# A change to a kernel

A Trainium2 kernel in raw Bass. Each change is traced through the code before it is run; then its result is given, and at the end why.

## The inputs

From the reference program:

~~~python
D_MODEL = 1024
BATCH = 1
SEQ = 1024
DEPTH = 1
DEC_BATCH = 8
DEC_SEQ = 4
PAST_LEN = 8192
PAGE_SIZE = 128
S5_WIDTH = D_MODEL // 4
S5_GROUP = 16
S5_GROUPS = S5_WIDTH // S5_GROUP
S5_STATE = 64
S5_DT_MIN = 1e-3
S5_DT_MAX = 1e-1
RW_WIDTH = D_MODEL // 2
RW_HEAD = 64
RW_HEADS = RW_WIDTH // RW_HEAD
RW_DECAY_LORA = 32
RW_AAA_LORA = 32
RW_GATE_LORA = 64
RW_COLS = 3 * RW_WIDTH + RW_DECAY_LORA + RW_AAA_LORA + RW_GATE_LORA
RW_SPLITS = (RW_WIDTH, 2 * RW_WIDTH, 3 * RW_WIDTH, 3 * RW_WIDTH + RW_DECAY_LORA,
             3 * RW_WIDTH + RW_DECAY_LORA + RW_AAA_LORA)
RW_GN_EPS = 1e-5 * RW_HEAD
HG_WIDTH = D_MODEL // 4
HG_HEAD = 64
HG_HEADS = HG_WIDTH // HG_HEAD
HG_CHUNK = 16
HG_GATE_FLOOR = 1e-30
N_BRANCH = 3
IN_COLS = S5_WIDTH + RW_COLS + 4 * HG_WIDTH + N_BRANCH * D_MODEL
D_FF = 256 * ((8 * D_MODEL // 3 + 255) // 256)
CONV_W = 3
RMS_EPS = 1e-6
F32 = jnp.float32
kernel_name = 'hybrid_s5_rwkv7_hgrn2_convffn_step'
~~~

The reference program's inputs, by name, type and shape:

~~~text
x_prompt: float32 [1, 1024, 1024]
x_sample: float32 [8, 4, 1024]
c_prompt: float32 [1, 1024]
c_sample: float32 [8, 1024]
state_s5: float32 [1, 8, 16, 64, 2]
state_rwkv_shift: float32 [1, 8, 1664]
state_rwkv: float32 [1, 8, 8, 64, 64]
state_hgrn: float32 [1, 8, 4, 64, 64]
state_ffn_conv: float32 [1, 8, 2, 5632]
w_ada: float32 [1, 1024, 6144]
b_ada: float32 [1, 6144]
g_mix: float32 [1, 1024]
g_ffn: float32 [1, 1024]
w_in: float32 [1, 1024, 6016]
s5_lambda_re: float32 [1, 16, 64]
s5_lambda_im: float32 [1, 16, 64]
s5_log_dt: float32 [1, 16]
s5_b_re: float32 [1, 16, 64, 16]
s5_b_im: float32 [1, 16, 64, 16]
s5_c_re: float32 [1, 16, 16, 64]
s5_c_im: float32 [1, 16, 16, 64]
s5_d: float32 [1, 256]
s5_w_glu: float32 [1, 256, 256]
s5_b_glu: float32 [1, 256]
rw_mu: float32 [1, 1664]
rw_w0: float32 [1, 512]
rw_w2: float32 [1, 32, 512]
rw_a0: float32 [1, 512]
rw_a2: float32 [1, 32, 512]
rw_g2: float32 [1, 64, 512]
rw_k_k: float32 [1, 512]
rw_k_a: float32 [1, 512]
rw_r_k: float32 [1, 8, 64]
rw_ln_w: float32 [1, 512]
rw_ln_b: float32 [1, 512]
hg_lb: float32 [1, 256]
hg_norm: float32 [1, 256]
w_lift_a: float32 [1, 256, 1024]
w_lift_b: float32 [1, 512, 1024]
w_lift_c: float32 [1, 256, 1024]
w_out: float32 [1, 1024, 1024]
w_up: float32 [1, 1024, 5632]
conv_w: float32 [1, 3, 5632]
conv_b: float32 [1, 5632]
w_down: float32 [1, 2816, 1024]
final_g: float32 [1024]
~~~

## The kernel

This version passes the check below. Parts that the changes do not touch are left out, as marked.

~~~python
import math
from contextlib import ExitStack
import concourse.bass as bass
from concourse import mybir
F32 = mybir.dt.float32
BF16 = mybir.dt.bfloat16
ALU = mybir.AluOpType
ACT = mybir.ActivationFunctionType
MUL, ADD, SUB, MAX = ALU.mult, ALU.add, ALU.subtract, ALU.max
P = 128
D = 1024
KT = D // P
TP = 1024
NS, LS = 8, 4
TS = NS * LS
T = TP + TS
# ... lines 17 to 19 left out
G, GW = 3, T // 3
NSEQ = 1 + NS
SW = 256
NJ = 8
# ... lines 24 to 26 left out
FF = 2816
FT = FF // P
# ... lines 29 to 32 left out
LEVELS = 6
# ... lines 34 to 36 left out
ROUND = 12582912.0
PI_SAFE = 3.1415925
# ... lines 39 to 45 stand in the diff
ROWS = (
    (("b_ada", 48), ("g_mix", 8), ("g_ffn", 8), ("final_g", 8), ("rw_mu", 13), ("rw_w0", 4), ("rw_a0", 4),
     ("rw_k_k", 4), ("rw_k_a", 4), ("rw_r_k", 4), ("rw_ln_w", 4), ("rw_ln_b", 4), ("hg_lb", 2), ("hg_norm", 2),
     ("s5_d", 2), ("s5_b_glu", 2)),
    (("s5_log_dt", 8), ("s5_lambda_re", 8), ("s5_lambda_im", 8), ("conv_b", 44), ("conv_w2", 44)),
# ... lines 51 to 56 left out
def weight_chunks():
    out = [("ada", c, 1) for c in range(4)]
    out += [("s5", 0, 2 * G), ("hg", 0, 4 * G), ("hg", 1, 4 * G)]
    for c in range(4):
        out += [("gate", c, 2 * G), ("ada", 4 + c, 1)]
    out += [("lora", 0, G)]
    for j in range(4):
        out += [("rkv", j, 3 * G), ("gate", 4 + j, 4 * G), ("ada", 8 + j, 1)]
# ... lines 65 to 71 stand in the diff
    ctx = ExitStack()
    def sb(name, shape, dt=F32):
        return ctx.enter_context(nc.sbuf_tensor(name, shape, dt))
    with ctx:
        XQ = 9
        hT = sb("hT", [P, KT, T])
# ... lines 78 to 103 left out
        def carve(off, *shape):
            n = math.prod(shape)
            assert off + n <= AR, (off, shape)
            a = arena[:, off:off + n]
            if len(shape) == 1:
                return a
            names = "abcde"[:len(shape)]
            return a.rearrange(f"p ({' '.join(names)}) -> p {' '.join(names)}", **dict(zip(names, shape)))
        ps = ctx.enter_context(nc.psum_tensor("ps", [P, 8, 512], F32))
        pb = [ps[:, i, :] for i in range(8)]
        sems = {}
        def sem(name):
            if name not in sems:
                sems[name] = ctx.enter_context(nc.semaphore(name))
            return sems[name]
        def par(name, j=0, n=1, lo=0, hi=P):
            for t, rows in enumerate(ROWS):
                at = 0
                for nm, k in rows:
                    if nm == name:
                        return PAR[lo:hi, t, at + j:at + j + n]
                    at += k
            raise KeyError(name)
# ... lines 127 to 131 left out
        xT = carve(0, KT, T)
# ... lines 133 to 172 left out
        Z = [carve(1065 * i, 1065) for i in range(4)]
# ... lines 174 to 177 left out
        Rc, Kc, C1, C2 = (carve(11940 + T * i, T) for i in range(4))
# ... lines 179 to 197 left out
        Lx = carve(23164, T)
        SR = C1[:, 0:512].rearrange("p (a b) -> p a b", a=8)
        SO = C1[:, 0:576].rearrange("p (a b) -> p a b", a=9)
        MG = carve(10496, KT, T)
        sg = carve(18944, 3, T)
# ... lines 203 to 213 stand in the diff
        sq3 = carve(21056, 2, T)
        chunks = weight_chunks()
        index = {(k, c): i for i, (k, c, _) in enumerate(chunks)}
        signals = [0]
        for _, _, n in chunks:
            signals.append(signals[-1] + n)
        w_in, w_up, w_down = I["w_in"][0], I["w_up"][0], I["w_down"][0]
        def wsrc(kind, c):
# ... lines 222 to 244 left out
            m0, q = c
            m1 = dict(HALVES)[m0]
            return [(0, m1 - m0, 256, w_down[P * m0:P * m1, 256 * q:256 * (q + 1)])]
        loads = []
# ... lines 249 to 252 left out
        def wslot(i, off, n, cols):
            return W[:, i % 2, off:off + n * cols].rearrange("p (k c) -> p k c", k=n)
        def gcol(g):
            return slice(g * GW, (g + 1) * GW)
# ... lines 257 to 259 left out
            return I["x_prompt"][0][P * i:P * (i + 1), :] if i < 8 else I["x_sample"].rearrange("n t d -> (n t) d")
        def xrow(i):
# ... lines 262 to 267 stand in the diff
        res_t = sb("res_t", [P, TS])
        ldt = sb("ldt", [NJ, 2])
# ... lines 270 to 286 left out
            return 8 * (c // 8) + 4 * (c % 2) + c % 8 // 2
        def vb(c, kind):
# ... lines 289 to 294 stand in the diff
        @block.sync
        def _(sp):
            n_small = [0]
            def small(dst, src):
                n_small[0] += 1
                sp.dma_start(dst, src).then_inc(sem("small_in"), 16)
# ... lines 301 to 304 left out
            sp.dma_start(crow[0:1, :], I["c_prompt"]).then_inc(sem("c_in"), 16)
            sp.dma_start(crow[1:NSEQ, :], I["c_sample"]).then_inc(sem("c_in"), 16)
            def weights(i):
                k, c, _ = chunks[i]
                if i >= 2:
                    sp.wait_ge(sem("gemm_done"), signals[i - 1])
                for off, n, cols, src in wsrc(k, c):
                    sp.dma_start(wslot(i, off, n, cols), src.rearrange("(k p) c -> p k c", p=P))\
                        .then_inc(sem(f"w_in{i % 2}"), 16)
            for i in range(4):
                sp.dma_start(xrow(i), xsrc(i)).then_inc(sem("x_in0"), 16)
            for i in range(2):
                weights(i)
            sp.wait_ge(sem("consts_ready"), 1)
            for t, rws in enumerate(ROWS):
                at = 0
                for nm, k in rws:
                    dst = rows[at:at + k, t, :]
                    if nm == "s5_log_dt":
                        sp.dma_start(ldt[:], I[nm][0].rearrange("(j g) -> j g", g=2)).then_inc(sem("ldt_in"), 16)
# ... lines 325 to 336 left out
            sp.wait_ge(sem("h_ready"), 1)
            for ri, nm in enumerate(("s5_b_re", "s5_b_im")):
                sp.dma_start(BRI[:, ri], I[nm][0].rearrange("(j g) p c -> (g p) j c", g=2)).then_inc(sem("s5_in"), 16)
            for ri, nm in enumerate(("s5_c_re", "s5_c_im")):
                src = I[nm][0].rearrange("(a g) c p -> (g c) a p", a=2)
                for dup in range(2):
                    sp.dma_start(CRI[:, ri, :, dup, :], src).then_inc(sem("s5_in"), 16)
            weights(index[("hg", 0)])
            weights(index[("hg", 1)])
            sp.wait_ge(sem("s5_set"), 4)
            sp.dma_start(wglu, I["s5_w_glu"][0].rearrange("(k p) c -> p k c", p=P)).then_inc(sem("s5_in"), 16)
            weights(index[("gate", 0)])
            sp.wait_ge(sem("y5_done"), NJ)
# ... lines 350 to 355 left out
            sp.wait_ge(sem("ada_done"), 8)
            sp.wait_ge(sem("hg_done"), 2)
            sp.wait_ge(sem("hg_stored"), 128)
            for lo, hi, nm in ((0, 32, "rw_w2"), (32, 64, "rw_a2"), (64, 128, "rw_g2")):
                sp.dma_start(Lw[lo:hi, :], I[nm][0]).then_inc(sem("lw_in"), 16)
            for j in range(4):
                if j:
                    weights(index[("rkv", j)])
                    sp.wait_ge(sem("rw_stored"), 64 * j)
# ... lines 365 to 371 left out
            sp.wait_ge(sem("rw_done"), 4)
            for i in range(2):
                load_x(i)
            for i in range(2, XQ):
                sp.wait_ge(sem("x_turned"), XQ + i - 1)
                load_x(i)
            for k in range(3):
                sp.wait_ge(sem(f"gate_saved{k}"), 16 * 24)
            for u in range(3 * KT):
# ... lines 381 to 389 stand in the diff
                        sp.wait_ge(sem("conv_turned"), n)
                    for b in range(2):
                        sp.dma_start(crw[0:16, 256 * b:256 * b + 256],
# ... lines 393 to 395 left out
        def _(pool):
            done = [0]
            def step(ins):
                done[0] += 1
                ins.then_inc(sem("pool_step"), 1)
                pool.wait_ge(sem("pool_step"), done[0])
# ... lines 402 to 417 left out
            for h in range(2):
# ... lines 419 to 432 left out
                for l in range(LEVELS):
                    B = 1 << l
# ... lines 435 to 463 left out
            for h in range(2):
                ct, st = prompt(j4(ctab, h)), prompt(j4(stab, h))
                A = [coarse[:, r, 4 * h:4 * h + 4, :].unsqueeze(3).to_broadcast([P, 4, 4, 64]) for r in range(2)]
                B = [fine[:, r, 4 * h:4 * h + 4, :].unsqueeze(2).to_broadcast([P, 4, 4, 64]) for r in range(2)]
# ... lines 468 to 480 left out
            def out(name, dst, src):
                stored[name] = stored.get(name, 0) + 16
                pool.dma_start(dst, src).then_inc(sem(name), 16)
# ... lines 484 to 508 left out
                    out("rw_stored", O["rw_s"][0][:, 2 * j + h].rearrange("n v k -> v n k"), SO[hp, 0:8, :])
# ... lines 510 to 516 stand in the diff
                    src = cvr[:, n % 2, 256 * b:256 * b + 256]
                    out(f"conv_stored{n % 2}", O["cv_p"][0, 0][:, cs], src[0:2, :])
                    out(f"conv_stored{n % 2}", O["cv_s"][0][:, :, cs].rearrange("n r c -> (n r) c"), src[2:18, :])
            for i in range(XQ):
# ... lines 521 to 526 left out
        def _(pe):
            readers = {}
            last_read = {}
            def take(*banks):
                for b in banks:
                    if b in last_read:
                        pe.wait_ge(sem(last_read[b][0]), last_read[b][1])
            def give(name, *banks):
                readers[name] = readers.get(name, 0) + 1
                for b in banks:
                    last_read[b] = (name, readers[name])
            def mm(out, lhsT, rhs, start=True, stop=True):
                return nc.tensor.matmul(out, lhsT, rhs, start=start, stop=stop, skip_group_check=True)
# ... lines 540 to 542 left out
            ring = [0]
            def gemm(w, c0, nk, rhs, reader):
                for g in range(G):
                    b = ring[0] % 6
                    ring[0] += 1
                    take(b)
                    for k in range(nk):
                        m = mm(pb[b][:, 0:GW], w[:, k, c0:c0 + P], rhs(k)[:, gcol(g)], k == 0, k == nk - 1)
                    m.then_inc(sem("gemm_done"), 1)
                    give(reader, b)
            def arrived(i):
                pe.wait_ge(sem(f"w_in{i % 2}"), loads[i])
# ... lines 555 to 559 left out
                w8 = wslot(index[("gate", c)], 0, 8, P * gate_tiles(c)[1])
# ... lines 561 to 564 left out
                    m.then_inc(sem("gemm_done"), 1)
# ... lines 566 to 572 left out
            def turn_x(base, beside=()):
                for i in range(XQ):
# ... lines 575 to 577 left out
                    if base:
                        pe.wait_ge(sem(f"x_in{i % 2}"), 16 * (i // 2 + 5 + i % 2))
                        src = xr[0:n, i % 2, :]
                    else:
                        pe.wait_ge(sem("xn_ready"), i + 1)
                        src = xrow(i)
# ... lines 584 to 602 left out
                m.then_inc(sem("gemm_done"), 1)
                give("ada_ev", b)
            def ada_cols(c, b):
                pe.wait_ge(sem("ada_ev"), c + 1)
                row = adaT[:, c % 2, :] if c < 4 else adaT2[:, c % 2, :] if c < 8 else adaT3
                at = 4 * c if c < 4 else 0
# ... lines 609 to 648 left out
            pe.wait_ge(sem("h_ready"), 1)
# ... lines 650 to 806 left out
            def gate(*ns):
# ... lines 808 to 849 left out
            for j in range(4):
# ... lines 851 to 968 left out
                last = LEVELS - 1
# ... lines 970 to 977 left out
                m.then_inc(sem("wy_done"), 1)
# ... lines 979 to 990 left out
                for s in range(2):
                    if s:
                        gates_part(4 + j, 7, 2, 4)
                    pe.wait_ge(sem("zt_ev"), level_at(j, last, s))
# ... lines 995 to 998 left out
                    if s:
                        m.then_inc(sem("wy_done"), 1)
                        give("wy_ev", 0, 1)
                    else:
                        take(2, 3)
# ... lines 1004 to 1010 stand in the diff
                    for c, par_, i, hp, sd in both(s):
# ... lines 1012 to 1149 left out
            for n in range(KT):
# ... lines 1151 to 1153 left out
                for br, (off, nk, y0) in enumerate(((0, 2, 0), (1024, 4, 2), (3072, 2, 6))):
# ... lines 1155 to 1161 left out
                    m.then_inc(sem("gemm_done"), 1)
                    give("lift_ev", b, b + 1, b + 2)
            pe.wait_ge(sem("mg_ready"), KT)
            for c in range(2):
                i = index[("out", c)]
                arrived(i)
                for q in range(4):
                    gemm(wslot(i, 0, 8, 512), P * q, 8, lambda k: MG[:, k, :], "res_ev")
# ... lines 1170 to 1206 stand in the diff
                    b = 2 * (i % 3) + half
                    take(b)
                    for q in range(4):
                        k = 4 * half + q
                        m = turn(pb[b][0:n, P * q:P * (q + 1)], hT[:, k, P * i:P * i + n])
# ... lines 1212 to 1214 left out
        def _(act):
            done = [0]
            def step(ins):
                done[0] += 1
                ins.then_inc(sem("act_step"), 1)
                act.wait_ge(sem("act_step"), done[0])
            def copy(out, in_):
                return nc.scalar.activation(out, in_, ACT.Copy)
# ... lines 1223 to 1226 left out
            copy(cs32[:, :, 0:NSEQ], csT[:, :, :]).then_inc(sem("cs_ready"), 1)
            def evac_x(base, beside=()):
                for i in range(XQ):
# ... lines 1230 to 1232 left out
                    for half in range(2):
                        b = 2 * (i % 3) + half
                        act.wait_ge(sem("x_half" if half == 0 else "x_turned"), XQ * base + i + 1)
                        copy((xT if base else hT)[:, 4 * half:4 * half + 4, P * i:P * i + n],
                             pb[b][:, :].rearrange("p (q t) -> p q t", q=4)[:, :, 0:n]).then_inc(sem("x_ev"), 1)
# ... lines 1238 to 1244 left out
                act.wait_ge(sem("gemm_done"), signals[index[("ada", c)] + 1])
# ... lines 1246 to 1288 left out
            act.wait_ge(sem("x_ev"), 2 * XQ)
# ... lines 1290 to 1292 left out
            ring = [0]
# ... lines 1294 to 1298 left out
                    act.wait_ge(sem("gemm_done"), count + g + 1)
# ... lines 1300 to 1313 left out
            base = signals[index[("s5", 0)]]
            act.wait_ge(sem("h_ready"), 1)
            for t in range(2):
                z_evac(compact(U5[:, t, :]), ACT.Copy, base + G * t)
            base = signals[index[("hg", 0)]]
            def y5_gelu(half):
                for j in range(4 * half, 4 * half + 4):
                    act.wait_ge(sem("y5_done"), j + 1)
                    q, src = slice(32 * (j % 4), 32 * (j % 4) + 32), pb[6 + (2 * NJ + j + 1) % 2]
# ... lines 1323 to 1343 left out
                act.wait_ge(sem("gemm_done"), signals[index[("gate", c)]] + n + 1)
# ... lines 1345 to 1352 left out
            def gate(*ns):
# ... lines 1354 to 1363 left out
            for t in range(2):
# ... lines 1365 to 1374 left out
                nc.scalar.activation(HK, wide(0)[:, 0:T], ACT.Square).then_inc(sem("hsq_ready"), 1)
# ... lines 1376 to 1392 left out
            T1, T2, T3 = (z[:, 0:T] for z in Z[1:])
            for j in range(4):
                if j:
                    act.wait_ge(sem("rw_done"), j)
                for q in range(3):
                    z_evac(zplace(Z[1 + q]), ACT.Copy, signals[index[("rkv", j)]] + G * q)
                if j == 0:
                    act.wait_ge(sem("lora_mixed"), 2)
                    copy(cs32b[:, :, 0:NSEQ], csT[:, :, :]).then_inc(sem("cs_ready"), 1)
# ... lines 1402 to 1415 stand in the diff
                nc.scalar.activation(T1, T1, ACT.Exp, scale=-C_DECAY).then_inc(sem("decays"), 1)
                for n in range(2):
# ... lines 1418 to 1424 left out
                for bt in range(2):
                    act.wait_ge(sem("tk_done"), 6 * j + 2 + bt)
                    copy(VB[:, bt].rearrange("p a b c t -> p (a b c t)"),
                         ps[:, 2 * bt:2 * bt + 2, :].rearrange("p b t -> p (b t)")).then_inc(sem("tk_ev"), 1)
                eight = lambda x, s: x[:, 8 * s:8 * s + 8, :].rearrange("p (a c) t -> p a (c t)", a=2)
                for bt in range(2):
                    act.wait_ge(sem("tk_done"), 6 * j + 4 + bt)
                    copy(eight(XT, bt), ps[:, 2 * bt:2 * bt + 2, 0:256]).then_inc(sem("tk_ev"), 1)
                act.wait_ge(sem("tk_done"), 6 * (j + 1))
                copy(LTm[:].rearrange("p c t -> p (c t)"), ps[:, 4:6, :].rearrange("p b t -> p (b t)"))\
                    .then_inc(sem("tk_ev"), 1)
                for l in range(1, LEVELS):
                    for s in range(2):
# ... lines 1438 to 1450 stand in the diff
                save_gate(4 + j, 8, pb[6])
                save_gate(4 + j, 9, pb[7])
                act.wait_ge(sem("dec_done"), 7 * j + 1)
                copy(dT[:].rearrange("p a b -> p (a b)"), pb[0][:, 0:192]).then_inc(sem("dec_copied"), 1)
                act.wait_ge(sem("dec_done"), 7 * j + 4)
                copy(dYb, pb[5][:, 0:64]).then_inc(sem("dec_copied"), 1)
                act.wait_ge(sem("dec_done"), 7 * j + 5)
                copy(dLTm, pb[0][:, 0:64]).then_inc(sem("dec_copied"), 1)
# ... lines 1459 to 1463 left out
                nc.scalar.activation(C2, C1, ACT.Square).then_inc(sem("ysq_ready"), 1)
# ... lines 1465 to 1467 left out
                copy(SO[:, 0:8, :].rearrange("p a b -> p (a b)"), pb[7][:, :]).then_inc(sem("rw_rows"), 1)
                copy(SO[:, 8, :], pb[6][:, 0:64]).then_inc(sem("rw_rows"), 1)
            for b in range(4):
                act.wait_ge(sem("sh_turned"), b + 1)
                n = 512 if b < 3 else P
                copy(shrow2[0:NSEQ, 512 * b:512 * b + n], pb[b][0:NSEQ, 0:n]).then_inc(sem("sh_rows"), 1)
# ... lines 1474 to 1477 left out
            def rows_out(n):
                act.wait_ge(sem("cob_turned"), n + 1)
# ... lines 1480 to 1531 stand in the diff
                n = xrows(i)
                if i >= 2:
                    act.wait_ge(sem(f"y_stored{i % 2}"), 16 * (i // 2))
                for half in range(2):
                    act.wait_ge(sem("y_turned"), 2 * i + half + 1)
                    copy(yrow[0:n, i % 2, 512 * half:512 * half + 512], pb[2 * (i % 3) + half][0:n, :])\
                        .then_inc(sem("y_rows"), 1)
        @block.vector
        def _(dve):
            counts = {}
            v = nc.vector
            def step(ins, name="dve_step"):
                counts[name] = counts.get(name, 0) + 1
                ins.then_inc(sem(name), 1)
                dve.wait_ge(sem(name), counts[name])
# ... lines 1547 to 1549 left out
            dec4 = lambda x: x.rearrange("p (n t) -> p n t", t=LS)
            def tt(out, a, b, op):
                return v.tensor_tensor(out, a, b, op)
            def stt(out, a, s, b, op0, op1):
                return v.scalar_tensor_tensor(out=out, in0=a, scalar=s, in1=b, op0=op0, op1=op1)
            step(v.memset(xrs, 1.0))
            dve.wait_ge(sem("x_squared"), XQ)
# ... lines 1557 to 1618 left out
            dve.wait_ge(sem("x_ev"), 2 * XQ)
# ... lines 1620 to 1623 left out
            dve.wait_ge(sem("h_ready"), 1)
# ... lines 1625 to 1764 left out
            for q in range(4):
                dve.wait_ge(sem("s5_lturned"), q + 1)
                src = pb[6 + (3 * NJ + q + 1) % 2][0:NSEQ, :].rearrange("p (j c) -> p j c", c=P)
# ... lines 1768 to 1779 left out
            def levels(t):
# ... lines 1781 to 1784 left out
                for l in range(LEVELS):
                    n, r = (T if l < 2 else TP), 1 << l
                    pair = lambda x: x[:, 0:n].rearrange("p (b i r) -> p b i r", i=2, r=r)
# ... lines 1788 to 1806 left out
            def scaled(t):
# ... lines 1808 to 1813 left out
                for i in range(2):
                    half = slice(TP // 2 * i, TP // 2 * (i + 1))
# ... lines 1816 to 1867 left out
            T1, T2, T3 = (z[:, 0:T] for z in Z[1:])
            pc = lambda i: ARp[:, :, i, :]
            for j in range(4):
                if j:
                    dve.wait_ge(sem("rw_stored"), 64 * j)
                dve.wait_ge(sem("sin_ev"), j + 1)
                dve.wait_ge(sem("z_ev"), (11 + 3 * (j + 1)) * G)
# ... lines 1875 to 1884 stand in the diff
                step(v.tensor_scalar(kn, bank3(0), 1e-24, None, MAX), "sum_ev")
                root(4 + 2 * j)
                step(stt(T3, T3, 2.0 ** 15, Y[:, 2 + j, :], MUL, MUL))
                dve.wait_ge(sem("decays"), 3 * (j + 1))
                for o, a, b in zip(pads(pc(0)), chunked(T3), chunked(T1)):
# ... lines 1890 to 1916 left out
                last = LEVELS - 1
                for l in range(1, LEVELS):
                    for s in range(2):
                        if l < last:
                            dve.wait_ge(sem("zx_done"), 8 * j + 2 * (l - 1) + s + 1)
                            x = X[:].rearrange("p (a s c) t -> p s a (c t)", a=2, s=2)[:, s]
                            step(tt(x, ps[:, 2 * s:2 * s + 2, 256:512], x, ADD), "zx_ev")
# ... lines 1924 to 1930 stand in the diff
                        idS[:, :].unsqueeze(1).to_broadcast([P, 16, RCH]), ADD), "gm_ev")
                def carry(c):
# ... lines 1933 to 1987 left out
            for n in range(KT):
                for br in range(3):
                    u = 3 * n + br
                    dve.wait_ge(sem("gemm_done"), signals[index[("lift", 0)]] + u + 1)
# ... lines 1992 to 1998 left out
                        step(tt(MG[:, n, :], MG[:, n, :], gt, ADD), "sg_used")
                step(v.memset(flag[:], 0.0), "mg_ready")
# ... lines 2001 to 2014 stand in the diff
                            step(ins, "res_ev")
                            continue
# ... lines 2017 to 2061 stand in the diff
    I = dict(zip(_INS, args[:len(_INS)]))
    O = dict(zip(("y_p", "y_s", "s5_p", "sh_p", "rw_p", "hg_p", "cv_p", "s5_s", "sh_s", "rw_s", "hg_s", "cv_s"),
# ... lines 2064 to 2086 left out
    for i, (shape, dtype) in enumerate(_OUTS):
# ... lines 2088 to 2092 left out
~~~

## The check

Each version is built for the chip and then run in the instruction-level simulator with its race detector on. The run must end, and the outputs must be finite and agree with the reference within bounds. A version can fail by a data race, a semaphore race, a deadlock, NaN or inf, wrong values, a read of memory that it has not written, or a refusal by the build. The simulator fills memory that was never written with NaN and refuses most reads of bytes that still belong to an earlier tile.

## Change 1, to the kernel above

~~~diff
--- before.py
+++ after.py
@@ -39,7 +39,9 @@
 RMS_EPS = 1e-6
 GN_EPS = 1e-5 * 64
 RING_OUT = 10 * G + 8 + 4 * G + 13 * G
-RING_UP = RING_OUT + 8 * G
+HT = T // 2
+HG = HT // 2
+PRODUCTS = 7
 N_SMALL = 24
 HK0 = 4
 HALVES = ((0, 12), (12, 22))
@@ -65,7 +67,7 @@
     out += [("lift", c, 12) for c in range(2)]
     out += [("out", c, 4 * G) for c in range(2)]
     for m0, m1 in HALVES:
-        out += [("up", m, 4 * G) for m in range(m0, m1, 2)]
+        out += [("up", m, 2 * PRODUCTS) for m in range(m0, m1, 2)]
         out += [("down", (m0, c), 2 * G) for c in range(4)]
     return out
 def trunk(nc, I, O):
@@ -203,11 +205,18 @@
         shrow2 = carve(22464, RC)
         FFh = carve(10496, 12, T)
         Yf = Y[:, :, :].rearrange("p a b -> p (a b)")
-        UL = 2 + TP + 6 * NS
+        UL = 2 + T + 6 * NS
         Uab = [Yf[:, UL * i:UL * (i + 1)] for i in range(4)]
-        Cab = [Yf[:, 4 * UL + T * i:4 * UL + T * (i + 1)] for i in range(3)]
-        crw = Yf[:, 7464:7976]
-        cob = Yf[:, 7976:8048].rearrange("p (a b) -> p a b", a=4)
+        Cb = Yf[:, 4 * UL:4 * UL + T]
+        crw = Yf[:, 5480:5992]
+        cob = Yf[:, 5992:6064].rearrange("p (a b) -> p a b", a=4)
+        four = lambda a: a.rearrange("p (k c) -> p k c", k=4)
+        BT2, BT3, BT1 = carve(0, 4, HT), carve(2112, 4, HT), carve(4224, 4, HT)
+        B11, B12, B21, B22 = (hT[:, 4 * a:4 * a + 4, HT * b:HT * (b + 1)] for a in range(2) for b in range(2))
+        BT4 = B12
+        xring = carve(6336, 2, T)
+        S124 = [[four(carve(8448 + 512 * i, 512)) for i in range(3)],
+                [four(carve(9984, 512))] + [four(Yf[:, 6064 + 512 * i:6576 + 512 * i]) for i in range(2)]]
         cvr = carve(23168, 2, 512)
         yrow = carve(10496, 2, D)
         sq2, rstd2 = carve(18944, 2, T), carve(21056, T)
@@ -262,6 +271,7 @@
             return Y[0:P, i, 0:D] if i < 8 else xr[0:TS, 0, :]
         gst = Z[0][:, 0:T].rearrange("p (b t) -> p b t", b=3)
         gates = nc.dram_tensor("gates", [24, P, T], F32, kind="Internal").ap()
+        xres = nc.dram_tensor("xres", [KT, P, T], F32, kind="Internal").ap()
         fine = fine.rearrange("p (r j t) -> p r j t", r=2, j=NJ)
         coarse = coarse.rearrange("p (r j t) -> p r j t", r=2, j=NJ)
         ctab, stab, mtab = (Y[:, 2:8, :].rearrange("p a b -> p (a b)")[:, NJ * M * i:NJ * M * (i + 1)] for i in range(3))
@@ -289,6 +299,20 @@
             return VB[:, c // 8, c % 2, kind, c % 8 // 2, :]
         def col64(n):
             return slice(RCH * n, RCH * (n + 1))
+        def blocks(r):
+            w = wslot(index[("up", 2 * (r // 2))], 2048 * (r % 2), 8, 256)
+            return [w[:, 4 * b:4 * b + 4, P * a:P * (a + 1)] for a in range(2) for b in range(2)]
+        def product(r, x):
+            return signals[index[("up", 2 * (r // 2))]] + PRODUCTS * (r % 2) + x
+        def slots(r):
+            return [2 * ((x - r) % 3) for x in range(3)]
+        def in_two(x):
+            return x.rearrange("p (g t) -> p g t", g=2)
+        def corner(r, a, b):
+            u = Uab[2 * (r % 2) + a]
+            return in_two(u[:, 2 + HT * b:2 + HT * (b + 1)])
+        def dec_of(u):
+            return u[:, 2 + T:UL].rearrange("p (n t) -> p n t", t=LS + 2)
         def wide(b):
             return ps[:, b:b + 3, :].rearrange("p b t -> p (b t)")
         block = ctx.enter_context(nc.Block())
@@ -381,9 +405,26 @@
                 if u >= 3:
                     sp.wait_ge(sem("sg_used"), u - 2)
                 sp.dma_start(sg[:, u % 3, :], gates[KT * (u % 3) + u // 3]).then_inc(sem(f"sg_in{u % 3}"), 16)
+            def x_back(m):
+                if m >= 2:
+                    sp.wait_ge(sem(f"x_put{m % 2}"), 16 * (m // 2))
+                sp.dma_start(xring[:, m % 2, :], xres[m]).then_inc(sem(f"x_in{m % 2}"), 16)
             for i in range(index[("out", 0)], len(chunks)):
                 k, c, _ = chunks[i]
                 weights(i)
+                if k == "down" and c == (0, 0):
+                    sp.wait_ge(sem("x_moved"), 16 * KT)
+                    x_back(0)
+                    x_back(1)
+                elif k == "down" and c[0] == 0:
+                    for m in ((2,), (3, 4), (5, 6))[c[1] - 1]:
+                        x_back(m)
+                elif k == "up" and c == HALVES[1][0]:
+                    x_back(7)
+                elif k == "down" and c[1] == 1:
+                    for m in range(KT):
+                        sp.wait_ge(sem(f"x_put{m % 2}"), 64)
+                        sp.dma_start(xT[:, m, :], xres[m]).then_inc(sem(f"x_in{m % 2}"), 16)
                 if k == "up":
                     n = c // 2
                     if n:
@@ -510,7 +551,17 @@
             pool.wait_ge(sem("sh_rows"), 4)
             out("sh_stored", O["sh_p"].rearrange("l n c -> (l n) c"), shrow2[0:1, :])
             out("sh_stored", O["sh_s"].rearrange("l n c -> (l n) c"), shrow2[1:NSEQ, :])
+            for m in range(KT):
+                pool.wait_ge(sem("res_ev"), G * (m + 1))
+                out("x_moved", xres[m], xT[:, m, :])
+            pool.wait_ge(sem("h_ready"), 2)
+            pool.wait_ge(sem("x_moved"), 16 * KT)
+            pool.tensor_tensor(BT3, B22, B12, SUB).then_inc(sem("t3_ready"), 1)
             for n in range(FT // 2):
+                if n == HALVES[0][1] // 2 - 1:
+                    for m in range(KT):
+                        pool.wait_ge(sem("res_ev"), 8 * G + G * (m + 1))
+                        out(f"x_put{m % 2}", xres[m], xring[:, m % 2, :])
                 pool.wait_ge(sem("conv_rows"), n + 1)
                 for b in range(2):
                     cs = slice(FF * b + 2 * P * n, FF * b + 2 * P * (n + 1))
@@ -1004,7 +1055,7 @@
                         pe.wait_ge(sem("wy_ev"), 2 * j + 1)
                     for c, par_, i, hp, sd in both(s):
                         m = mm(pb[2 + par_][sd, col64(c // 2)], XT[hp, lane(c), :], W0[hp, pos(c), :])
-                m.then_inc(sem("u0_done"), 1)
+                m.then_inc(sem("wy_done"), 1)
                 give("u0_ev", 2, 3)
                 take(4, 5)
                 for s in range(2):
@@ -1170,37 +1221,73 @@
             norm(1)
             pe.wait_ge(sem("h_ready"), 2)
             def last_rows(n):
-                pe.wait_ge(sem("cob_ready"), n + 1)
+                pe.wait_ge(sem("cob_made"), 4 * (n + 1))
                 take(7)
                 for q in range(4):
                     m = turn(pb[7][0:18, P * q:P * (q + 1)], cob[:, q, :])
                 m.then_inc(sem("cob_turned"), 1)
                 give("conv_rows", 7)
+            def multiply(b, A, B, first=True, last=True):
+                for g in range(2):
+                    for k in range(4):
+                        m = mm(pb[b + g][:, 0:HG], A[:, k, :], B[:, k, HG * g:HG * (g + 1)], first and k == 0, last and k == 3)
+                m.then_inc(sem("gemm_done"), 1)
+            def pair(r):
+                A11, A12, A21, A22 = blocks(r)
+                S1, S2, S4 = S124[r % 2]
+                x, y, z = slots(r)
+                take(x, x + 1)
+                multiply(x, A11, B11, True, False)
+                take(y, y + 1)
+                pe.wait_ge(sem("s_sums"), 4 * r + 2)
+                if r == 0:
+                    pe.wait_ge(sem("h_ready"), 4)
+                multiply(y, S2, BT2)
+                pe.wait_ge(sem("p12_ev"), 2 * r + 1)
+                multiply(x, A12, B21, False, True)
+                take(z, z + 1)
+                pe.wait_ge(sem("s_sums"), 4 * r + 3)
+                if r == 0:
+                    pe.wait_ge(sem("t3_ready"), 1)
+                multiply(z, A21, BT3)
+                pe.wait_ge(sem("comb"), 5 * r + 1)
+                multiply(y, S1, BT1, True, False)
+                pe.wait_ge(sem("p12_ev"), 2 * r + 2)
+                if r == 0:
+                    pe.wait_ge(sem("h_ready"), 5)
+                multiply(x, A22, BT4)
+                pe.wait_ge(sem("s_sums"), 4 * r + 4)
+                pe.wait_ge(sem("comb"), 5 * r + 3)
+                multiply(y, S4, B22, False, True)
+                for b, at in ((x, 4), (y, 5), (z, 2)):
+                    last_read[b] = last_read[b + 1] = ("comb", 5 * r + at)
             for half, (m0, m1) in enumerate(HALVES):
                 for mt_ in range(m0, m1, 2):
                     n = mt_ // 2
+                    arrived(index[("up", mt_)])
+                    pair(2 * n)
+                    if n:
+                        last_rows(n - 1)
                     pe.wait_ge(sem("conv_in"), 32 * (n + 1))
                     take(6)
                     for q in range(4):
                         m = turn(pb[6][:, 16 * q:16 * q + 16], crw[0:16, P * q:P * (q + 1)])
                     m.then_inc(sem("conv_turned"), 1)
-                    give("cst_ev", 6)
-                    i = index[("up", mt_)]
-                    arrived(i)
-                    for q in range(2):
-                        for s in range(2):
-                            gemm(wslot(i, 2048 * s, 8, 256), P * q, 8, h, "u_in")
-                    if n:
-                        last_rows(n - 1)
-                pe.wait_ge(sem("ff_ready"), m1)
+                    last_read[6] = ("u_in", 4 * (n + 1))
+                    pair(2 * n + 1)
+                pe.wait_ge(sem("ff_ready"), m1 - 2)
                 for c in range(4):
                     i = index[("down", (m0, c))]
                     arrived(i)
                     for q in range(2):
-                        gemm(wslot(i, 0, m1 - m0, 256), P * q, m1 - m0, lambda k: FFh[:, k, :], "res_ev")
+                        def ff(k):
+                            if c == 0 and q == 0 and k >= m1 - m0 - 2:
+                                pe.wait_ge(sem("ff_ready"), m0 + k + 1)
+                            return FFh[:, k, :]
+                        gemm(wslot(i, 0, m1 - m0, 256), P * q, m1 - m0, ff, "res_ev")
             last_rows(FT // 2 - 1)
             norm(2)
-            pe.wait_ge(sem("h_ready"), 3)
+            pe.wait_ge(sem("h_ready"), 6)
             for i in range(XQ):
                 n = xrows(i)
                 for half in range(2):
@@ -1402,14 +1489,14 @@
                 act.wait_ge(sem("sin_done"), j + 1)
                 copy(Sin[:].rearrange("p a b -> p (a b)"), pb[6][:, :]).then_inc(sem("sin_ev"), 1)
                 copy(X[:, :, :], idS[:, :].unsqueeze(1).to_broadcast([P, 16, RCH])).then_inc(sem("x_unit"), 1)
-                act.wait_ge(sem("mixed"), 3 * (j + 1))
+                act.wait_ge(sem("mixed"), 5 * j + 3)
                 act.wait_ge(sem("sum_done"), 7 * j + 1)
                 nc.scalar.activation(three(T1), bank3(0), ACT.Sigmoid, bias=par("rw_w0", j)).then_inc(sem("lora_ev"), 1)
                 act.wait_ge(sem("sum_done"), 7 * j + 2)
                 nc.scalar.activation(three(T2), bank3(3), ACT.Sigmoid, bias=par("rw_a0", j)).then_inc(sem("lora_ev"), 1)
-                act.wait_ge(sem("kraw_ready"), j + 1)
+                act.wait_ge(sem("mixed"), 5 * j + 4)
                 nc.scalar.activation(Y[:, 2 + j, :], T3, ACT.Square).then_inc(sem("ksq_ready"), 1)
-                act.wait_ge(sem("cums_ready"), j + 1)
+                act.wait_ge(sem("mixed"), 5 * (j + 1))
                 nc.scalar.activation(C2, C1, ACT.Exp, scale=-C_DECAY).then_inc(sem("decays"), 1)
                 act.wait_ge(sem("decays"), 3 * j + 1)
                 nc.scalar.activation(C1, C1, ACT.Exp, scale=C_DECAY).then_inc(sem("decays"), 1)
@@ -1438,13 +1525,13 @@
                         act.wait_ge(sem("yy_done"), level_at(j, l, s))
                         copy(eight(Yb, s), ps[:, 2 * s:2 * s + 2, 0:256]).then_inc(sem("yy_ev"), 1)
                     if l == 1:
-                        act.wait_ge(sem("wy_done"), 2 * j + 1)
+                        act.wait_ge(sem("wy_done"), 3 * j + 1)
                         copy(W0[:].rearrange("p c t -> p (c t)"), ps[:, 6:8, :].rearrange("p b t -> p (b t)"))\
                             .then_inc(sem("wy_ev"), 1)
                     if l == 3:
                         save_gate(4 + j, 5, pb[7])
                 save_gate(4 + j, 6, pb[6])
-                act.wait_ge(sem("wy_done"), 2 * (j + 1))
+                act.wait_ge(sem("wy_done"), 3 * j + 2)
                 copy(YT[:].rearrange("p c t -> p (c t)"), ps[:, 0:2, :].rearrange("p b t -> p (b t)"))\
                     .then_inc(sem("wy_ev"), 1)
                 save_gate(4 + j, 7, pb[7])
@@ -1480,52 +1567,53 @@
                 if n >= 2:
                     act.wait_ge(sem(f"conv_stored{n % 2}"), 64 * (n // 2))
                 copy(cvr[0:18, n % 2, :], pb[7][0:18, :]).then_inc(sem("conv_rows"), 1)
+            def decode_rows(r):
+                n, s = r // 2, r % 2
+                act.wait_ge(sem("conv_turned"), n + 1)
+                act.wait_ge(sem("comb"), 5 * (r + 1))
+                for a in range(2):
+                    u = Uab[2 * s + a]
+                    src = 2 * s + a
+                    copy(dec_of(u)[:, :, 0:2], pb[6][:, 16 * src:16 * src + 16].rearrange("p (n r) -> p n r", r=2))
+                    copy(dec_of(u)[:, :, 2:], u[:, 2 + TP:2 + T].rearrange("p (n t) -> p n t", t=LS))\
+                        .then_inc(sem("u_in"), 1)
+                act.wait_ge(sem("u_in"), 2 * (r + 1))
+            def state_rows(r):
+                n, s = r // 2, r % 2
+                if n and not s:
+                    rows_out(n - 1)
+                for a in range(2):
+                    u = Uab[2 * s + a]
+                    src = 2 * s + a
+                    copy(cob[:, src, 0:2], u[:, TP:TP + 2])
+                    copy(cob[:, src, 2:18].rearrange("p (n r) -> p n r", r=2), dec_of(u)[:, :, 4:6])\
+                        .then_inc(sem("cob_made"), 1)
+                act.wait_ge(sem("cob_made"), 2 * (r + 1))
+            def gelu(p):
+                act.wait_ge(sem("conv_a"), p + 1)
+                f = FFh[:, p - (0 if p < HALVES[0][1] else HALVES[1][0]), :]
+                nc.scalar.activation(f, f, ACT.Gelu_apprx_tanh).then_inc(sem("gelu_done"), 1)
             act.wait_ge(sem("mg_ready"), KT + 1)
-            ring[0] = RING_UP
-            for mt_ in range(0, FT, 2):
-                n = mt_ // 2
-                half = 0 if mt_ < HALVES[0][1] else 1
-                if mt_ == HALVES[1][0]:
-                    ring[0] += 8 * G
-                act.wait_ge(sem("conv_turned"), n + 1)
-                for q in range(4):
-                    src = (q % 2) * 2 + q // 2
-                    if n:
-                        act.wait_ge(sem("u_used"), 4 * n + q - 3)
-                    u = Uab[q]
-                    dec = u[:, 2 + TP:UL].rearrange("p (n t) -> p n t", t=LS + 2)
-                    m = copy(dec[:, :, 0:2], pb[6][:, 16 * src:16 * src + 16].rearrange("p (n r) -> p n r", r=2))
-                    if q == 3:
-                        m.then_inc(sem("cst_ev"), 1)
-                    z0 = signals[index[("up", mt_)]] + G * q
-                    for g in range(G):
-                        b = ring[0] % 6
-                        ring[0] += 1
-                        act.wait_ge(sem("gemm_done"), z0 + g + 1)
-                        k = min(GW, TP - g * GW)
-                        m = copy(u[:, 2 + g * GW:2 + g * GW + k], pb[b][:, 0:k])
-                        if k < GW:
-                            m = copy(dec[:, :, 2:], pb[b][:, k:GW].rearrange("p (n t) -> p n t", t=LS))
-                        m.then_inc(sem("u_in"), 1)
-                    if q % 2:
-                        p = 2 * n + q // 2
-                        if p == HALVES[1][0]:
-                            act.wait_ge(sem("res_ev"), 16 * G)
-                        act.wait_ge(sem("conv_a"), p + 1)
-                        nc.scalar.activation(FFh[:, p - (0 if p < HALVES[0][1] else HALVES[1][0]), :], Cab[p % 2],
-                                             ACT.Gelu_apprx_tanh).then_inc(sem("gelu_done"), 1)
-                act.wait_ge(sem("u_in"), G * 4 * (n + 1))
-                if n:
-                    rows_out(n - 1)
-                    act.wait_ge(sem("cob_turned"), n)
-                for q in range(4):
-                    src = (q % 2) * 2 + q // 2
-                    u = Uab[q]
-                    dec = u[:, 2 + TP:UL].rearrange("p (n t) -> p n t", t=LS + 2)
-                    copy(cob[:, src, 0:2], u[:, TP:TP + 2])
-                    m = copy(cob[:, src, 2:18].rearrange("p (n r) -> p n r", r=2), dec[:, :, 4:6])
-                m.then_inc(sem("cob_ready"), 1)
-                act.wait_ge(sem("cob_ready"), n + 1)
+            for m0, m1 in HALVES:
+                for r in range(m0, m1):
+                    x, y, z = slots(r)
+                    turned = r > m0 and r % 2 == 1
+                    if r > m0:
+                        decode_rows(r - 1)
+                    act.wait_ge(sem("gemm_done"), product(r, 1))
+                    if r >= 2:
+                        act.wait_ge(sem("u_used"), 2 * (r - 1))
+                    copy(corner(r, 0, 1), ps[:, x:x + 2, 0:HG]).then_inc(sem("p12_ev"), 1)
+                    if r > m0:
+                        state_rows(r - 1)
+                    if turned:
+                        gelu(r - 1)
+                    act.wait_ge(sem("gemm_done"), product(r, 3))
+                    copy(corner(r, 0, 0), ps[:, x:x + 2, 0:HG]).then_inc(sem("p12_ev"), 1)
+                    if turned:
+                        gelu(r)
+                decode_rows(m1 - 1)
+                state_rows(m1 - 1)
             rows_out(FT // 2 - 1)
             norm(2)
             for i in range(XQ):
@@ -1875,10 +1963,10 @@
                 mix(Z[1], j, C1, flat(Rc), "mixed")
                 mix(Z[2], 4 + j, C1, flat(Kc), "mixed")
                 mix(Z[3], 8 + j, C1, pads(Vp), "mixed")
-                step(v.tensor_scalar(T3, Kc, par("rw_k_k", j), None, MUL), "kraw_ready")
+                step(v.tensor_scalar(T3, Kc, par("rw_k_k", j), None, MUL), "mixed")
                 dve.wait_ge(sem("lora_ev"), 2 * j + 1)
                 step(v.tensor_tensor_scan(C1, resets[:], T1, 0.0, MUL, ADD))
-                step(tt(T1, C1, T1, SUB), "cums_ready")
+                step(tt(T1, C1, T1, SUB), "mixed")
                 dve.wait_ge(sem("lora_ev"), 2 * j + 2)
                 dve.wait_ge(sem("sum_done"), 7 * j + 3)
                 kn = three(Y[:, 2 + j, :])
@@ -1924,7 +2012,7 @@
                         dve.wait_ge(sem("zt_done"), level_at(j, l, s))
                         xt = XT[:, 8 * s:8 * s + 8, :].rearrange("p c t -> p (c t)")
                         step(tt(xt, pb[4 + s], xt, ADD), "zt_ev")
-                dve.wait_ge(sem("u0_done"), j + 1)
+                dve.wait_ge(sem("wy_done"), 3 * (j + 1))
                 step(v.tensor_copy(U0[:].rearrange("p c t -> p (c t)"), ps[:, 2:4, :].rearrange("p b t -> p (b t)")), "u0_ev")
                 dve.wait_ge(sem("gm_done"), 3 * j + 1)
                 step(tt(Gm[:], ps[:, 0:2, :].rearrange("p b (c t) -> p (b c) t", t=RCH),
@@ -2001,14 +2089,17 @@
             dve.wait_ge(sem("mod_rest"), 8)
             scales(1)
             res = [RING_OUT]
-            def residual(base, gate, n_norm=None):
+            def residual(base, gate, n_norm=None, place=lambda m: xT[:, m, :], behind=None):
                 for m_ in range(KT):
+                    if m_ == KT - 1 and behind:
+                        behind()
+                    home = place(m_)
                     for g in range(G):
                         b = res[0] % 6
                         res[0] += 1
                         dve.wait_ge(sem("gemm_done"), base + G * m_ + g + 1)
                         n = min(GW, TP - g * GW)
-                        x = xT[:, m_, g * GW:g * GW + n]
+                        x = home[:, g * GW:g * GW + n]
                         gt = MOD[:, gate + m_, :]
                         ins = stt(x, pb[b][:, 0:n], gt[:, 0:1], x, MUL, ADD)
                         if n == GW:
@@ -2017,45 +2108,86 @@
                         step(ins)
                         d = dec4(res_t[:])
                         step(tt(d, dec4(pb[b][:, n:GW]), gt[:, 1:].unsqueeze(2).to_broadcast([P, NS, LS]), MUL))
-                        x = xT[:, m_, TP:T]
+                        x = home[:, TP:T]
                         step(tt(x, x, res_t[:], ADD), "res_ev")
                     if n_norm is not None:
                         squares(n_norm, m_)
             dve.wait_ge(sem("x_ev"), 4 * XQ)
-            residual(signals[index[("out", 0)]], 16, 1)
+            def sums(r, lo, hi):
+                i = index[("up", 2 * (r // 2))]
+                dve.wait_ge(sem(f"w_in{i % 2}"), loads[i])
+                A11, A12, A21, A22 = blocks(r)
+                S1, S2, S4 = S124[r % 2]
+                for o, a, b, op in ((S1, A21, A22, ADD), (S2, S1, A11, SUB), (A21, A11, A21, SUB), (S4, A12, S2, SUB))[lo:hi]:
+                    step(tt(o, a, b, op), "s_sums")
+            def conv(r, a):
+                s, p = r % 2, 2 * (r // 2) + a
+                u = Uab[2 * s + a]
+                f = FFh[:, p - (0 if p < HALVES[0][1] else HALVES[1][0]), :]
+                c = Cb if s else f
+                ch = FT * s + p
+                for o, src in ((c[:, 0:TP], [u[:, k:k + TP] for k in range(3)]),
+                               (dec4(c[:, TP:T]), [dec_of(u)[:, :, k:k + LS] for k in range(3)])):
+                    if len(o.shape) == 3:
+                        dve.wait_ge(sem("u_in"), 2 * r + a + 1)
+                    for k in range(3):
+                        wk = par(f"conv_w{k}", ch)
+                        if k == 0:
+                            ins = v.tensor_scalar(o, src[k], wk, par("conv_b", ch), MUL, ADD)
+                        else:
+                            ins = stt(o, src[k], wk, o, MUL, ADD)
+                        step(ins, "u_used" if k == 2 and len(o.shape) == 3 else "dve_step")
+                if s:
+                    dve.wait_ge(sem("gelu_done"), p + 1)
+                    step(tt(f, f, Cb, MUL), "ff_ready")
+                else:
+                    step(v.memset(res_t[:, 0:1], 0.0), "conv_a")
+            def combined(r, x, out, a, b, op):
+                dve.wait_ge(sem("gemm_done"), product(r, x))
+                step(tt(out, a, ps[:, b:b + 2, 0:HG], op), "comb")
+            dve.wait_ge(sem("x_ev"), 4 * XQ)
+            residual(signals[index[("out", 0)]], 16, 1, behind=lambda: sums(0, 0, 4))
             dve.wait_ge(sem("sh_stored"), 32)
             normed(1)
             shifted(1)
+            dve.wait_ge(sem("x_moved"), 16 * KT)
+            step(tt(BT1, B12, B11, SUB), "h_ready")
+            step(tt(BT2, B22, BT1, SUB), "h_ready")
+            dve.wait_ge(sem("t3_ready"), 1)
+            step(tt(BT4, BT2, B21, SUB), "h_ready")
             for i in range(4):
                 step(v.memset(Uab[i][:, 0:2], 0.0))
             step(v.memset(res_t[:, 0:1], 0.0), "mg_ready")
             for half, (m0, m1) in enumerate(HALVES):
-                for p in range(m0, m1):
-                    for s in range(2):
-                        q = 4 * (p // 2) + 2 * (p % 2) + s
-                        dve.wait_ge(sem("u_in"), G * (q + 1))
-                        if s == 0 and p >= 2:
-                            dve.wait_ge(sem("gelu_done"), p - 1)
-                        u = Uab[q % 4]
-                        c = Cab[p % 2] if s == 0 else Cab[2]
-                        dec = u[:, 2 + TP:UL].rearrange("p (n t) -> p n t", t=LS + 2)
-                        ch = FT * s + p
-                        for k in range(3):
-                            wk = par(f"conv_w{k}", ch)
-                            for o, src in ((c[:, 0:TP], u[:, k:k + TP]), (dec4(c[:, TP:T]), dec[:, :, k:k + LS])):
-                                final = k == 2 and len(o.shape) == 3
-                                if k == 0:
-                                    ins = v.tensor_scalar(o, src, wk, par("conv_b", ch), MUL, ADD)
-                                else:
-                                    ins = stt(o, src, wk, o, MUL, ADD)
-                                step(ins, "u_used" if final else "dve_step")
-                        if s == 0:
-                            step(v.memset(res_t[:, 0:1], 0.0), "conv_a")
-                    dve.wait_ge(sem("gelu_done"), p + 1)
-                    f = FFh[:, p - m0, :]
-                    step(tt(f, f, Cab[2], MUL), "ff_ready")
-                res[0] += 2 * (m1 - m0) * G
-                residual(signals[index[("down", (m0, 0))]], 40, 2 if half else None)
+                for r in range(m0, m1):
+                    x, y, z = slots(r)
+                    c11, c12, c21, c22 = (corner(r, a, b) for a in range(2) for b in range(2))
+                    if r > m0:
+                        conv(r - 1, 0)
+                    dve.wait_ge(sem("p12_ev"), 2 * r + 1)
+                    combined(r, 2, c12, c12, y, ADD)
+                    if r > m0:
+                        conv(r - 1, 1)
+                    combined(r, 4, c21, c12, z, ADD)
+                    if r + 1 < m1:
+                        sums(r + 1, 0, 2)
+                    combined(r, 5, c22, c21, y, ADD)
+                    if r + 1 < m1:
+                        sums(r + 1, 2, 4)
+                    combined(r, 6, c21, c21, x, SUB)
+                    combined(r, 7, c12, c12, y, ADD)
+                conv(m1 - 1, 0)
+                conv(m1 - 1, 1)
+                if half == 0:
+                    def ring_place(m):
+                        dve.wait_ge(sem(f"x_in{m % 2}"), 144 + 16 * (m // 2 + 1))
+                        return xring[:, m % 2, :]
+                    residual(signals[index[("down", (m0, 0))]], 40, None, ring_place, lambda: sums(m1, 0, 4))
+                else:
+                    def again_place(m):
+                        dve.wait_ge(sem(f"x_in{m % 2}"), 208 + 16 * (m // 2 + 1))
+                        return xT[:, m, :]
+                    residual(signals[index[("down", (m0, 0))]], 40, 2, again_place)
             normed(2)
             step(v.memset(flag[:], 0.0), "h_ready")
 def build(nc, args):
~~~

### Trace

1. Hunks in order.
- Constants: HT=528, HG=264, PRODUCTS=7; an `up` chunk signals 14.
- Carves: UL=1106, `Cb`, `crw`, `cob`, `BT1`..`BT4`, `xring`, `S124`; DRAM `xres`; helpers `product`, `slots`, `corner`.
- SP: `x_back` into `xring`, and a late reload of `xT`.
- Pool: `x_moved` and `x_put` stores, and the `BT3` subtraction.
- PE: `u0_done` becomes `wy_done`; `pair` uses banks 0-5; `last_rows` changes.
- ACT: `mixed` and `wy_done` counts; new `decode_rows`, `state_rows`, `gelu`.
- DVE: `mixed` counts; `place` and `behind` in `residual`; `sums`, `conv`, `combined`; `ring_place`, `again_place`.

2. Layout. `Yf`: 4*1106=4424, `Cb` ends at 5480, `crw` at 5992, `cob` at 6064, the S tiles at 7088, below the former 8048. Arena: three BT tiles of 2112 reach 6336, `xring` reaches 8448, S tiles reach 10496, exactly where `FFh` begins. No two live new carves overlap; the BT tiles and the ring do lie over `xT`.

3. Is the seven-product algebra right? The x bank holds P1, which ACT copies to c12. DVE adds S2*T2 (product 2), then c21 = c12 + (A11-A21)*T3 (4), c22 = c21 + S1*T1 (5), c21 -= A22*T4 (6), and c12 += S1*T1+S4*B22 (7). c11 is x after product 3. With T1=B12-B11, T2=B22-T1, T3=B22-B12 and T4=T2-B21, this is the Winograd form. `PRODUCTS * (r % 2) + x` matches one increment per `multiply`.

4. Banks. `slots(0)`=(0,2,4), `slots(1)`=(4,0,2), `slots(2)`=(2,4,0). For r=1, x=4 takes the z of r=0, released at comb 2. `combined` steps `comb` five times per r: y at 1, z at 2, y at 3, x at 4, y at 5. Product 3 waits `p12_ev` 2r+1, 5 waits comb 5r+1, 6 waits `p12_ev` 2r+2, and 7 waits comb 5r+3, so each read precedes the next write. The removed ring counts were 72 and 60, multiples of 6, so `res[0]` still agrees with the PE ring.

5. Could S tiles or weights be overwritten early? `sums(r+1,0,2)` follows `combined(r,4)`, whose `gemm_done` implies that r-1 finished. A21 is rewritten in place, and PE waits `s_sums` 4r+3 before reading it. A slot reload needs the whole chunk's products. Closed.

6. BT writes. BT3 on Pool waits `h_ready` 2 and `x_moved` 128. DVE waits `x_moved` 128 before BT1, and `t3_ready` before it overwrites B12. PE waits h_ready 4 for BT2 and 5 for BT4. The final norm is then h_ready 6, as PE now expects. Pool touches only SBUF there, so no operand of its subtraction is in PSUM, which GpSimd cannot access.

7. Convolution buffers. `u_used` rises by 2 per r. At r=2 ACT waits for 2, which is r=0's use; at r=21 it waits for 40, r=19's use. `decode_rows(r)` waits comb 5(r+1) and `conv_turned` n+1, and PE turns those rows before `pair(2n+1)`. Bank 6 is released at `u_in` 4(n+1), which the two increments per r reach. `cob_made` is 4 per n, and `rows_out(n-1)` waits `cob_turned` before ACT rewrites `cob`. For r=1, `gelu(0)` waits conv_a 1 and `gelu(1)` waits 2; DVE supplies the latter once `p12_ev` 3 is up. No cycle appears.

8. Merged counts. `wy_done` gets three PE increments per j, with waits 3j+1, 3j+2 and 3(j+1). `mixed` gets five DVE increments per j, with ACT waits 5j+3, 5j+4 and 5j+5. Any other waiter on `mixed` would stand in left-out lines.

9. First use of the ring. `x_in0` and `x_in1` stand at 144: `16 * (i // 2 + 5 + i % 2)` gives 144 for i=8 and for i=7. `x_back(2)` waits `x_put0` 16, so m=0's load, update and store are over. DVE waits 160, 176, 192 and 208 on each parity, and only one load per semaphore is ever in flight. SP progress also holds: `x_back(4)` needs the residual of m=2, whose weights, chunk (0,1), are already loaded; `x_back(7)` needs m=5. `behind` waits for `up` 12's weights, which SP issues before `x_back(7)`. Closed.

10. Late reload, at `down` (12,1). `weights(i)` has waited for the end of `up` 20, so PE reads of the BT tiles are over, and both `x_put` semaphores reach 64 before m=6 and m=7 touch the ring area. The destination is safe. What do the completion counts show? SP runs `for m in range(KT)`: `wait_ge(x_put, 64)`, then `dma_start(xT[:, m, :], xres[m]).then_inc(sem(f"x_in{m % 2}"), 16)`. After m=1 the waits are already met, so m=0, 2, 4, 6 are issued on `x_in0` with nothing between them, and m=1, 3, 5, 7 likewise on `x_in1`.

11. DVE's `again_place(0)` waits `x_in0` at 208+16=224, m=2 waits 240, m=4 waits 256 and m=6 waits 272. From 208, four transfers can add 64. The level 224 can be met by shares of m=2, 4 and 6 while part of m=0 has not landed. The Trainium skill, "DMA: Bandwidth & Descriptors", says that two DMAs in flight on one semaphore can satisfy an intermediate wait before the earlier has landed, and that completion is not FIFO per issuing engine. Being on SP's queue does not order the increments of these loads.

12. Is there another order between load m=0 and the DVE read? Before reading, the residual also waits `gemm_done` for `down` (12,0), which depends on weights on `w_in`, not on `x_in0`. No engine waits on m=0 alone, and m=2's issue does not depend on DVE having consumed m=0. Only the waits at 272, at m=6 and m=7, cover every increment of their semaphore. Other places differ: `x_moved` is waited at its total of 128, the ring is throttled by `x_put`, and `sg_in` is throttled by `sg_used`.

13. Weighing. Banks, algebra, counts and layout hold in the printed lines. The fault left is the partial waits on `x_in0` and `x_in1` in the last residual. Different increments can meet them on any schedule that the program permits, whatever the actual timing. The unordered read of `xT` follows from the same fault, but the ambiguous wait comes before it. The forecast is a semaphore race reported at the `xT` reload of the second `down` half.

Verdict before the run: it fails with a semaphore race (chance of passing: 17 in 100).

### Result

The version failed with a semaphore race.

~~~text
SemaphoreRace: DVE (I-17593) waits for semaphore $101 x_in0 >= 224, which can be met by SP (I-347) (incremented it to 224) and also by SP (I-359) (incremented it to 272): on hardware the wait may pass after either.
~~~

## Trying a fix

Steps 10 to 12 found this: `x_in0 >= 224` is the m=0 wait in `again_place`, met by SP's unthrottled load I-347 or I-359. Only the total, 208 + 64 = 272, identifies every load on either parity; demanding it keeps the batched reload and adds no semaphore.

~~~diff
--- before.py
+++ after.py
@@ -2186,5 +2186,5 @@
                 else:
                     def again_place(m):
-                        dve.wait_ge(sem(f"x_in{m % 2}"), 208 + 16 * (m // 2 + 1))
+                        dve.wait_ge(sem(f"x_in{m % 2}"), 208 + 16 * (KT // 2))
                         return xT[:, m, :]
                     residual(signals[index[("down", (m0, 0))]], 40, 2, again_place)
~~~

At 272 every reload on that semaphore has landed, so no partial share can satisfy the wait. No cycle is added: SP issues all eight loads after `up` 20 and the `x_put` totals, without needing the last residual. The first half's ring is throttled by `x_put`, so its partial counts stand. The remaining risk is a second fault, in an overlap or a left-out waiter, that the first report hid. Chance of passing: 77 in 100.

The patched version passed the check.

The pass confirms that full-count waits remove the race, and that no further fault shows in the simulator; the patched version was not run on a chip. The patch cures the fault: at 272 all four reloads of a parity have landed. It gives up overlap between the first tiles' update and the later reloads. Holding each reload on SP until DVE has used the previous one of its parity would be another place to mend, with the last loads moved behind later `down` chunks.

## Why change 1 failed

A partial count on a semaphore identifies a given load only if each later load on it is ordered after the wait for that count, or after the increments that the wait counts, for example by a wait on SP itself. The Trainium skill's DMA page gives the reason: completion is not FIFO per issuing engine, and shares of later DMAs can fill an intermediate count. Before the change there was no reload: `residual` updated `xT` in place. A chip would be exposed too: DVE could read the place of m=0 before its reload has landed, where bytes of `BT2` still lie (not run).

The trace in hindsight. The forecast was right. Steps 10 and 11 decided it and hold: the `x_put` waits are met once and then separate nothing, so several loads can reach the first level waited for. The pass of the patched version, which changes only this wait, settles for the simulator the doubts on algebra, banks, layout and the `comb`, `u_used` and `x_put` counts in steps 2 to 9. Step 8 left other waiters on `mixed` to left-out lines, and step 6 took the `h_ready` count before the new increments from `shifted`, whose body is not printed.

To carry over. When a change reloads several tiles by DMA on one semaphore, check whether each later load is ordered after the wait for the earlier one, or after the earlier one's increments; if none is, then of the waits on that semaphore only the one for the full total shows that any given tile has landed.
